# A change to a kernel

A Trainium2 kernel in raw Bass. Each change is traced through the code before it is run; then its result is given, and at the end why.

## The inputs

From the reference program:

~~~python
D_MODEL = 1024
BATCH = 1
SEQ = 1024
DEPTH = 2
DEC_BATCH = 8
DEC_SEQ = 8
PAST_LEN = 2048
PAGE_SIZE = 128
N_EVEN = (DEPTH + 1) // 2
N_ODD = DEPTH // 2
HEAD_DIM = 64
NSA_HEADS = 8
NSA_KV_HEADS = 2
NSA_GROUP = NSA_HEADS // NSA_KV_HEADS
CMP_BLOCK = 64
SEL_BLOCK = CMP_BLOCK
CMP_HIDDEN = 64
SEL_TOPK = 16
NSA_WINDOW = 512
SEL_FORCE = 1.0e4
SSM_HEADS = 8
SSM_HEAD_DIM = 64
SSM_D_INNER = SSM_HEADS * SSM_HEAD_DIM
SSM_GROUPS = 2
SSM_STATE = 128
SSM_CONV = 4
SSM_CHUNK = 128
SSM_CONV_DIM = SSM_D_INNER + 2 * SSM_GROUPS * SSM_STATE
SWA_HEADS = 16
SWA_KV_HEADS = 2
SWA_GROUP = SWA_HEADS // SWA_KV_HEADS
SWA_WINDOW = 128
FFN_HIDDEN = -(-8 * D_MODEL // (3 * 256)) * 256
Q_BLK = 128
RMS_EPS = 1e-6
NSA_WIDTH = NSA_HEADS * HEAD_DIM
NSA_KV_WIDTH = 2 * NSA_KV_HEADS * HEAD_DIM
EVEN_SPLITS = (NSA_WIDTH, NSA_KV_WIDTH, NSA_KV_WIDTH, NSA_KV_WIDTH, 3 * NSA_HEADS, SSM_D_INNER, SSM_CONV_DIM, SSM_HEADS)
EVEN_PROJ = sum(EVEN_SPLITS)
F32 = jnp.float32
~~~

The reference program's inputs, by name, type and shape:

~~~text
x_prompt: float32 [1, 1024, 1024]
x_sample: float32 [8, 8, 1024]
cache_nsa_cmp_kv: float32 [1, 160, 128, 2, 2, 64]
cache_nsa_slc_kv: float32 [1, 160, 128, 2, 2, 64]
state_nsa_win_kv: float32 [1, 8, 512, 2, 2, 64]
state_ssm: float32 [1, 8, 8, 64, 128]
state_ssm_conv: float32 [1, 8, 3, 1024]
state_swa_kv: float32 [1, 8, 128, 2, 2, 64]
page_table: int32 [8, 16]
norm_mix: float32 [2, 1024]
norm_ffn: float32 [2, 1024]
norm_final: float32 [1024]
w_in_even: float32 [1, 1024, 2848]
w_out_even: float32 [1, 1024, 1024]
cmp_pe_k: float32 [1, 64, 64]
cmp_w1_k: float32 [1, 64, 64, 64]
cmp_w2_k: float32 [1, 64, 64]
cmp_pe_v: float32 [1, 64, 64]
cmp_w1_v: float32 [1, 64, 64, 64]
cmp_w2_v: float32 [1, 64, 64]
ssm_conv_w: float32 [1, 4, 1024]
ssm_conv_b: float32 [1, 1024]
ssm_dt_bias: float32 [1, 8]
ssm_a_log: float32 [1, 8]
ssm_d: float32 [1, 8]
ssm_norm: float32 [1, 512]
w_in_odd: float32 [1, 1024, 1280]
w_out_odd: float32 [1, 1024, 1024]
swa_sinks: float32 [1, 16]
w_gate_up: float32 [2, 1024, 5632]
w_down: float32 [2, 2816, 1024]
~~~

## The kernel

This version passes the check below. Parts that the changes do not touch are left out, as marked.

~~~python
from contextlib import ExitStack
import numpy as np
import concourse.bass as bass
from concourse import mybir
F32 = mybir.dt.float32
F32R = mybir.dt.float32r
I32 = mybir.dt.int32
ALU = mybir.AluOpType
ACT = mybir.ActivationFunctionType
AX_X = mybir.AxisListType.X
P = 128
HALF = 64
D_MODEL = 1024
KC = D_MODEL // P
SEQ = 1024
NB = 8
DL = 8
TS = NB * DL
T = SEQ + TS
PT = SEQ // P
NT = PT + 1
PAST = 2048
PAGE = 128
NPAGE = PAST // PAGE
ALLPAGES = NB * NPAGE
HD = 64
G = 2
R0 = 4
R1 = 8
BLK = 64
NCB = PAST // BLK
PCB = SEQ // BLK
TOPK = 16
WIN0 = 512
# ... lines 35 to 45 left out
NEG = -1.0e30
# ... lines 47 to 50 left out
WSLOTS = 2
# ... lines 52 to 61 left out
LD = 8
STAGES = ["mix", "dec", "dense0", "swa", "swa_dec", "dense1"]
END = {name: 4 * (n + 1) for n, name in enumerate(STAGES)}
def slopes(n):
    return 2.0 ** (-8.0 * np.arange(1, n + 1) / n)
def constants():
# ... lines 68 to 75 left out
    dw = dist[:, SEQ - WIN0 - P:]
# ... lines 77 to 85 left out
    b2, g, r, t = p // 64, p // 32 % 2, p // 8 % 4, p % 8
# ... lines 87 to 89 left out
    dw = WIN0 + t[:, None] - np.arange(WIN0)[None]
    c["dec_win"] = np.where(dw <= WIN0, -sl[:, None] * dw, NEG)
    c["dec_cmp"] = -sl[:, None] * (PAST + t[:, None] - ((np.arange(NCB) + 1) * BLK - 1)[None])
    j = np.arange(TS)
    bp = np.arange(NB // 2)
# ... lines 95 to 102 stand in the diff
    g1, r1 = p // 64, p // 8 % 8
    sl1 = s1[g1 * R1 + r1]
    dw = WIN1 + t[:, None] - np.arange(WIN1)[None]
# ... lines 106 to 135 left out
        self.engine, self.sem, self.n = engine, sem, 0
# ... lines 137 to 140 left out
def build(nc, d, const):
    ctx = ExitStack()
    with ctx:
# ... lines 144 to 146 left out
        def sem(name):
            if name not in sems:
                sems[name] = ctx.enter_context(nc.semaphore(name))
            return sems[name]
        x0, h0, kv0, q0, z0, b0, w0 = 0, 8704, 17408, 24536, 28888, 33240, 42160
# ... lines 152 to 166 left out
        def at(start, *shape, parts=P):
            size = int(np.prod(shape))
            v = arena[0:parts, start:start + size]
            if len(shape) == 2:
                v = v.rearrange("p (a b) -> p a b", a=shape[0])
            if len(shape) == 3:
                v = v.rearrange("p (a b c) -> p a b c", a=shape[0], b=shape[1])
            if len(shape) == 4:
                v = v.rearrange("p (a b c e) -> p a b c e", a=shape[0], b=shape[1], c=shape[2])
            return v
        xT = at(x0, KC, T)
# ... lines 178 to 180 left out
        qT = at(q0, R0, T)
        zT = at(z0, R0, T)
        xbc = at(b0, XC, XW)
        xc = xbc[:, :, 0:T]
        oN = qT
# ... lines 186 to 194 left out
        ident = sb("ident", [P, P])
        ones = sb("ones", [P, P])
        cols = sb("cols", [P, 84])
# ... lines 198 to 211 left out
        qbd = sb("qbd", [P, NB, 64])
# ... lines 213 to 215 left out
        small = sb("small", [P, 64])
        ps = ctx.enter_context(nc.psum_tensor("ps", [P, 8, 512], F32))
        stage_end = sem("stage_end")
# ... lines 219 to 229 left out
        slc_pages = d["cache_nsa_slc_kv"][0].rearrange("n p a g e -> n p (a g e)")
# ... lines 231 to 289 left out
        DENSE0 = len(dense)
# ... lines 291 to 334 left out
        def gain(kind, l=0):
            return {"mix": KC * l, "ffn": 2 * KC + KC * l, "final": 4 * KC, "ssm": 5 * KC}[kind]
# ... lines 337 to 375 left out
        free_b = b0 + R0 * T
        loads = {
            "setup_in": [(rows84[0:16], d["norm_mix"].rearrange("l (c p) -> (l c) p", p=P)),
                         (rows84[16:32], d["norm_ffn"].rearrange("l (c p) -> (l c) p", p=P)),
                         (rows84[32:40], d["norm_final"].rearrange("(c p) -> c p", p=P)),
                         (rows84[40:44], d["ssm_norm"][0].rearrange("(c p) -> c p", p=P)),
                         (rows84[44:76], d["ssm_conv_w"][0].rearrange("k (c p) -> (k c) p", p=P)),
# ... lines 383 to 399 left out
        def load(e, name, after=None):
            if after:
                e.wait_ge(stage_end, END[after])
            for dst, src in loads[name]:
                e.dma_start(dst, src).then_inc(sem(name), 16)
        def loaded(e, name):
            e.wait_ge(sem(name), 16 * len(loads[name]))
# ... lines 407 to 416 left out
        rs_flat = rstd[:].rearrange("p a b -> p (a b)")[:, 0:T]
        PIECES = [("kv", m, i) for m in range(3) for i in range(NT)]
        for kind, units in (("x", XC), ("q", R0), ("z", R0)):
# ... lines 420 to 436 left out
        def step_wait(e, engine, name):
            e.wait_ge(sem(f"front_{engine}"), FRONT_STEPS[engine].index(name) + 1)
# ... lines 439 to 566 left out
            pe.wait_ge(sem("xc"), XC)
# ... lines 568 to 765 left out
            nc.scalar.activation(xc[:, c], acc[c % 2], ACT.Silu).then_inc(sem("xc"), 1)
# ... lines 767 to 778 left out
            pool.dma_start(d["x_spill"], xraw.rearrange("p c t -> p (c t)")).then_inc(sem("x_spilled"), 16)
# ... lines 780 to 817 left out
        def page_loads(e, pool_view, slot, first, count, semaphore):
            pages = [e.value_load(table[0:1, first + i:first + i + 1], min_val=0, max_val=159) for i in range(count)]
            for i, page in enumerate(pages):
                e.dma_start(slot(i), pool_view[bass.ds(page, 1)].rearrange("a p n -> p (a n)")).then_inc(semaphore, 16)
# ... lines 822 to 1053 left out
        def ssm_act(act, E, evict):
            def operands(c):
# ... lines 1056 to 1065 left out
                nc.scalar.activation(m_de[s][0:n], m_de[s][0:n], ACT.Exp).then_inc(sem("ssm_de"), 1)
                act.wait_ge(sem("ssm_min"), k + 1)
                nc.scalar.activation(m_seg[s][0:n, :, 0:n], m_seg[s][0:n, :, 0:n], ACT.Exp).then_inc(sem("ssm_l"), 1)
            operands(PT)
            evict(2)
            for b in range(NB):
# ... lines 1072 to 1074 left out
                nc.scalar.copy(s0t, ps[:, 4 * (1 - b % 2)]).then_inc(sem("s0t_ready"), 1)
# ... lines 1076 to 1078 left out
            for c in range(PT):
# ... lines 1080 to 1082 left out
                if c == 3:
                    step_wait(act, "dve", "kc_max")
                    nc.scalar.activation(sc, sc, ACT.Exp).then_inc(sem("front_act"), 1)
                evict(SSM_PIECES[c])
            piece_evicted(act, len(PIECES) - 1)
            for j in range(4):
                nc.scalar.activation(zT[:, j], zT[:, j], ACT.Silu).then_inc(sem("z_silu"), 1)
        def ssm_pool(pool, E):
# ... lines 1091 to 1094 left out
            step_wait(pool, "dve", "final")
            pool.dma_start(d["ssm_prompt"][0, 0].rearrange("(c h) e n -> (h e) c n", h=2),
                           s0t.rearrange("p (c n) -> p c n", c=4)).then_inc(sem("ssm_fin_stored"), 16)
# ... lines 1098 to 1102 left out
        loads["cmp_bias_in"] = [(bias_cmp, const["bias_cmp"].rearrange("p i h n -> p i (h n)")),
                                (cmp_diag, const["cmp_diag"].rearrange("p (r c) -> p r c", r=R0))]
        cm, cden = cst[:, 264:328], cst[:, 328:392]
        kS, kW = at(h0, 1, T)[:, 0], at(h0 + T, 1, T)[:, 0]
# ... lines 1107 to 1116 stand in the diff
        VA = HD + 2
        def v_ones(br, i, g):
            c = 256 * br + g * VA
            return kvt[:, i, c:c + HD + 1]
        def key_tiles(u):
            _, i, br = UNITS[u]
# ... lines 1123 to 1136 left out
        def attn_pool(pool, E):
            pool.wait_ge(stored, 16 * stores[0])
            pool.wait_ge(sem("kt_tr"), 2)
            for br in range(2):
                c = 256 * br
                for g in range(G):
                    E.chain(nc.gpsimd.tensor_copy(kvt[:, 0:PT, c + g * VA:c + g * VA + HD],
# ... lines 1144 to 1149 stand in the diff
                piece_evicted(pe, p)
            for k, (dst0, col) in enumerate(((0, 0), (3, 256))):
# ... lines 1152 to 1158 left out
            step_wait(pe, "dve", "kc_p")
# ... lines 1160 to 1162 left out
            pe.wait_ge(sem("kt_s"), 1)
            pe.wait_ge(sem("kt_w"), 1)
            n_units = len(UNITS)
            def score(u):
                r, i, br = UNITS[u]
                j0, n = key_tiles(u)
                big = n > 4 or u > 0 and key_tiles(u - 1)[1] > 4
                if u >= (1 if big else 2):
                    pe.wait_ge(sem("at_scored"), 2 * u if big else 2 * u - 2)
                for a in range(0, n * P, 512):
                    b = min(a + 512, n * P)
                    for g in range(G):
                        half = slice(g * HD, (g + 1) * HD)
                        mm = nc.tensor.matmul(scores(u, g)[:, a:b], qT[half, r, toks(i)],
                                              (kS, kW)[br][half, j0 * P + a:j0 * P + b], start=True, stop=True)
                mm.then_inc(sem("at_qk"), 1)
# ... lines 1179 to 1190 left out
            def values(u, g):
                r, i, br = UNITS[u]
                ri = u // 2
                pe.wait_ge(sem(f"at_copied{g}"), first_chunk[u + 1])
                if br == 0 and g == 0:
                    if ri == 0:
                        pe.wait_ge(sem("v_ones"), 4)
                        step_wait(pe, "dve", "pc")
                    if ri >= 2:
                        pe.wait_ge(sem("at_oT"), ri - 1)
                j0, n = key_tiles(u)
                c = (2 * br + g) * VA
                for j in range(n):
                    mm = nc.tensor.matmul(ps[:, 6 + ri % 2, c:c + HD + 1], pt2[u % 2][:, g, j], v_ones(br, j0 + j, g),
                                          start=j == 0, stop=j == n - 1)
                mm.then_inc(sem("at_pv"), 1)
            def mix(ri):
                r, i, _ = UNITS[2 * ri]
# ... lines 1209 to 1225 left out
            pe.wait_ge(sem("z_summed"), R0 - 1)
# ... lines 1227 to 1237 left out
        def attn_dve(dve, E):
# ... lines 1239 to 1241 left out
            v.tensor_tensor(vbd, ps[:, 2, 256:384].unsqueeze(1).to_broadcast([P, R0, P]), cmp_diag, ALU.mult)\
                .then_inc(sem("kt_s"), 1)
            step_wait(dve, "pe", "turned")
# ... lines 1245 to 1249 left out
            def score(u, g):
                _, i, br = UNITS[u]
                n = key_tiles(u)[1] * P
                bias = (bias_s, bias_w)[br]
                if g == 0:
                    dve.wait_ge(sem("at_qk"), u + 1)
                if u >= 3:
                    dve.wait_ge(sem(f"at_tr{g}"), first_chunk[u - 2])
                m = 2 * (u % 4) + g
                v.tensor_tensor_reduce(sp3[u % 3][:, g, 0:n], scores(u, g), bias[:, g, bias.shape[2] - n:], -1.0, -NEG,
                                       ALU.add, ALU.min, negm[:, m:m + 1]).then_inc(sem("at_scored"), 1)
            def finish(ri):
                r, i, _ = UNITS[2 * ri]
# ... lines 1263 to 1267 left out
                gt = gates[:, i].rearrange("p (g r k) -> p k g r", g=G, r=R0)[:, 1:3, :, r]
                ch(v.tensor_tensor(s4, s4, gt, ALU.mult))
                if ri >= 2:
# ... lines 1271 to 1277 stand in the diff
                    ch(v.tensor_scalar(bias_w, bias_w, 0.5, None, ALU.mult))
                for c in range(2):
# ... lines 1280 to 1285 left out
                if step in Z_STEPS:
                    j = Z_STEPS.index(step)
                    if j < R0:
                        dve.wait_ge(sem("z_silu"), j + 1)
# ... lines 1290 to 1305 stand in the diff
            n_units = len(UNITS)
            def expo(u, g):
# ... lines 1308 to 1312 left out
            def out(ri):
                r, i, _ = UNITS[2 * ri]
                act.wait_ge(sem("at_ot"), ri + 1)
                nc.scalar.copy(oN[:, r, toks(i)], ps[:, 6 + ri % 2, 384:512]).then_inc(sem("at_oT"), 1)
            for step in range(1, n_units + 5):
                for c in range(2):
                    if step <= n_units:
                        expo(step - 1, c)
                    if 2 <= step < n_units + 2 and c < len(chunks(step - 2)):
                        copy_chunk(act, nc.scalar.copy, step - 2, c, 1)
                if step >= 6 and step % 2 == 0:
                    out(step // 2 - 3)
# ... lines 1325 to 1380 stand in the diff
                part = slice(b % 2 * HD, (b % 2 + 1) * HD)
                nc.tensor.matmul(ps[part, 0, b // 2 * NCB:(b // 2 + 1) * NCB], qbd[:, b], kcT[:, b * NCB:(b + 1) * NCB],
                                 start=True, stop=True)
            for bp in range(NB // 2):
# ... lines 1385 to 1430 stand in the diff
                                else dw[:, i * P:(i + 1) * P]
                            mm = nc.tensor.transpose(bank[:, i * P:(i + 1) * P], src, ident[:])
                    else:
                        nc.tensor.transpose(bank[0:TS, 0:P], ds[:, NCB], ident[:])
# ... lines 1435 to 1556 stand in the diff
            for _ in range(count):
                n = E.dense
                E.dense += 1
                s = n % WSLOTS
                pool.wait_ge(wd_ready[s], wd_count[n])
                E.chain(nc.gpsimd.tensor_copy(w_hi[s], w_raw[s]))
                nc.gpsimd.tensor_tensor(w_lo[s], w_raw[s], w_hi[s].bitcast(F32), ALU.subtract).then_inc(w_split, 1)
# ... lines 1564 to 1570 left out
        def products(n, by_pass):
            kinds = ("hh", "hl", "lh")
# ... lines 1573 to 1575 left out
        def split_unit(pe, E, s, n, w_of, x_of, before=None, by_pass=False, midway=None):
# ... lines 1577 to 1603 left out
        def late_sums_pe(pe, E, tokens=False):
# ... lines 1605 to 1613 left out
        def sums_act(act, E):
            act.wait_ge(sem("sums"), E.after("sums", 2) + 1)
            E.chain(nc.scalar.activation(rs_flat[:, 0:SEQ], ps[:, 6:8].rearrange("p b c -> p (b c)"), ACT.Ln,
                                         scale=1.0 / D_MODEL, bias=eps_c[:]))
            nc.scalar.activation(rs_flat[:, 0:SEQ], rs_flat[:, 0:SEQ], ACT.Exp, scale=-0.5).then_inc(sem("rs_done"), 1)
            act.wait_ge(sem("sums"), E.count["sums"])
            E.chain(nc.scalar.activation(rs_flat[:, SEQ:], ps[:, 6, 0:TS], ACT.Ln, scale=1.0 / D_MODEL, bias=eps_c[:]))
            nc.scalar.activation(rs_flat[:, SEQ:], rs_flat[:, SEQ:], ACT.Exp, scale=-0.5).then_inc(sem("rs_done"), 1)
        def token_sums_act(act, E):
# ... lines 1623 to 1626 left out
            nc.scalar.activation(rtok[0:TS, PT:], rtok[0:TS, PT:], ACT.Exp, scale=-0.5).then_inc(sem("rtok_done"), 1)
        def residual_act(act, E, g0, split=True):
            for u in range(KC):
                act.wait_ge(sem("x_new"), E.after("x_new") + 1)
                g = cols[:, g0 + u:g0 + u + 1]
                nc.scalar.activation(h_hi[u] if split else spot_b[u], xT[:, u], ACT.Copy, scale=g)\
                    .then_inc(sem("h_hi" if split else "hg"), 1)
# ... lines 1634 to 1640 stand in the diff
                dve.wait_ge(sem("x_sq"), E.after("x_sq") + 1)
# ... lines 1642 to 1647 left out
            def low(u):
                dve.wait_ge(sem("h_hi"), E.after("h_hi") + 1)
                v.scalar_tensor_tensor(out=h_lo[u], in0=xT[:, u], scalar=cols[:, g0 + u:g0 + u + 1],
# ... lines 1651 to 1658 stand in the diff
                if g0 is not None:
# ... lines 1660 to 1681 left out
        def out_act(act, E, l):
            for k in range(KC):
                nc.scalar.copy(o_hi[l][k], o_of[l](k)).then_inc(sem("o_hi"), 1)
# ... lines 1685 to 2064 left out
        def _(pe):
            E = Engine(pe, nc.tensor, "pe")
            body = {"mix": (front_pe, attn_pe), "dec": (dec_pe,), "swa": (swa_pe,), "swa_dec": (swa_dec_pe,)}
# ... lines 2068 to 2079 left out
        def _(act):
            E = Engine(act, nc.scalar, "act")
            body = {"mix": (front_act, attn_act), "dec": (dec_act,), "swa": (swa_act,), "swa_dec": (swa_dec_act,)}
# ... lines 2083 to 2099 left out
        def _(dve):
            E = Engine(dve, nc.vector, "dve")
            body = {"mix": (front_dve, attn_dve), "dec": (dec_dve,), "swa": (swa_dve,), "swa_dec": (swa_dec_dve,)}
# ... lines 2103 to 2113 left out
                        store_copy(dve, lambda o, i, r: nc.vector.tensor_scalar(o, i, r, None, ALU.mult), 0)
                E.end_stage(name)
# ... lines 2116 to 2129 stand in the diff
            pool.wait_ge(stored, 16 * stores[0])
        @block.sync
        def _(sp):
            sent = [0]
            def weights(upto):
                while sent[0] < upto:
# ... lines 2136 to 2138 left out
                    for dst, src in panels[n](wp[n % SLOTS] if n else w_kv0):
                        sp.dma_start(dst, src).then_inc(w_ready[n % SLOTS], 16)
                    sent[0] += 1
            dense_sent = [0]
            def dense_weights(upto):
                while dense_sent[0] < upto:
                    n = dense_sent[0]
                    if n >= WSLOTS:
                        sp.wait_ge(*dense_done[n - WSLOTS])
                    w = w_raw[n % WSLOTS].rearrange("p (a b) -> p a b", a=KC)
                    for dst, src in dense[n](w):
# ... lines 2150 to 2165 stand in the diff
            dense_weights(len(dense))
            store_sp(sp)
# ... lines 2168 to 2170 left out
            sp.wait_ge(sem("ssm_fin_stored"), 16)
            sp.wait_ge(sem("s0_stored"), 16 * NB)
def kernel(**inputs):
# ... lines 2174 to 2176 left out
    arrays, d, const = {}, {}, {}
# ... lines 2178 to 2181 left out
    for name, a in constants().items():
        arrays[f"const_{name}"] = a
        const[name] = nc.dram_tensor(f"const_{name}", a.shape, mybir.dt.from_np(a.dtype), kind="ExternalInput").ap()
    for name, shape in OUTPUTS:
        d[name] = nc.dram_tensor(f"out_{name}", shape, F32, kind="ExternalOutput").ap()
    d["x_spill"] = nc.dram_tensor("x_spill", (P, KC * T), F32).ap()
# ... lines 2188 to 2190 left out
~~~

## The check

Each version is built for the chip and then run in the instruction-level simulator with its race detector on. The run must end, and the outputs must be finite and agree with the reference within bounds. A version can fail by a data race, a semaphore race, a deadlock, NaN or inf, wrong values, a read of memory that it has not written, or a refusal by the build. The simulator fills memory that was never written with NaN and refuses most reads of bytes that still belong to an earlier tile.

## Change 1, to the kernel above

~~~diff
--- before.py
+++ after.py
@@ -95,8 +95,10 @@
     own = (j // DL)[None, None] == (2 * bp[None, :, None] + b2[:, None, None])
     dn = t[:, None, None] - (j % DL)[None, None]
     c["dec_new"] = np.where(own & (dn >= 0), -sl[:, None, None] * dn, NEG)
-    q = 64 * b2 + 32 * g + t
-    c["over_heads"] = (q[:, None] == q[None, :]) * 1.0
+    row = 32 * np.arange(NB // 2)[:, None] + 16 * b2[None] + 8 * g[None] + t[None]
+    c["pair_sum"] = (96 + row[0][:, None] == np.arange(224)[None, :]) * 1.0
+    c["pair_back"] = (p[:, None, None] == row[None]).sum(1) * 1.0
+    c["pair_own"] = (p[:, None] // 32 == bp[None, :]) * 1.0
     c["earlier"] = np.broadcast_to(np.arange(NCB)[None, :] < np.arange(NCB)[:, None], (P, NCB, NCB)) * 1.0
     c["tok_rows"] = ((j[:, None, None]) == (DL * (2 * bp[None, :, None] + b2[None, None]) + t[None, None])) * 1.0
     c["gate_pick"] = ((np.arange(G * R0)[None, :] == (g * R0 + r)[:, None])[:, :, None] * np.ones(3)).reshape(P, 24)
@@ -1107,10 +1109,9 @@
         bias_s = at(h0 + 2 * T, G, SEQ)
         bias_w = at(h0 + 2 * T + 2048, G, WIN0 + P)
         sp3 = [at(s, G, SEQ) for s in (h0 + 2 * T + 3328, w0, w0 + 2048)]
-        pt2 = [at(s, G, PT, P) for s in (free_b + 1536, w0 + 4096)]
+        pt2 = [at(s, G, PT, P) for s in (40112, w0 + 4096)]
         ob = [at(h0 + 2 * T + 5376 + k * 256, 2, P) for k in range(2)]
-        after_s = free_b + 6208 + NPAGE * 256
-        knew = at(after_s + 144, 2, TS)
+        knew = at(16768, 2, TS)
         negm, scal = small[:, 0:8], small[:, 16:24]
         loads["bias_in"] = [(bias_s, const["bias_slc"]), (bias_w, const["bias_win"])]
         UNITS = [(r, i, br) for r in range(R0) for i in range(PT) for br in range(2)]
@@ -1144,6 +1145,12 @@
                                                   kvt[:, 0:PT, c + P + g * HD:c + P + (g + 1) * HD]))
                 for g in range(G):
                     nc.gpsimd.memset(kvt[:, 0:PT, c + g * VA + HD:c + g * VA + HD + 1], 1.0).then_inc(sem("v_ones"), 1)
+            pool.wait_ge(sem("kt_s"), 1)
+            for b in range(2):
+                window_load(pool, b)
+        def window_load(e, b):
+            e.dma_start(rw[b % 4], d["state_nsa_win_kv"][0, b].rearrange("(j p) a g e -> p j (a g e)", p=P))\
+                .then_inc(sem(f"win_in{b % 4}"), 16)
         def attn_pe(pe, E):
             step_wait(pe, "dve", "final")
             for p in range(len(PIECES) - 2, len(PIECES)):
@@ -1271,7 +1278,18 @@
                     dve.wait_ge(sem("at_ot"), ri - 1)
                 v.tensor_tensor(ob[ri % 2].rearrange("p b (g e) -> p (b g) e", g=G), got[:, :, 0:HD],
                                 s.unsqueeze(2).to_broadcast([P, 4, HD]), ALU.mult).then_inc(sem("at_o"), 1)
+            def new_rows():
+                dve.wait_ge(sem("kt_w"), 1)
+                v.tensor_copy(knew[:, 0], kS[:, SEQ:])
+                v.tensor_copy(knew[:, 1], kW[:, SEQ:])
+                ch(v.memset(qbd[:], 0.0))
+                for g in range(G):
+                    half = slice(g * HD, (g + 1) * HD)
+                    v.tensor_copy(qbd[half, :, g * 32:(g + 1) * 32].rearrange("p b (r t) -> p b r t", r=R0),
+                                  qT[half, :, SEQ:].rearrange("p r (b t) -> p b r t", b=NB))
             for step in range(n_units + 4):
+                if step == 28:
+                    new_rows()
                 if step < n_units and step and UNITS[step][1:] == (0, 0):
                     dve.wait_ge(sem("at_scored"), 2 * step)
                     v.tensor_scalar(bias_s, bias_s, 0.5, None, ALU.mult)
@@ -1290,16 +1308,9 @@
                         v.tensor_tensor(zT[:, j], zT[:, j], xc[:, j], ALU.mult).then_inc(sem("z_gated"), 1)
                     if j >= 2:
                         dve.wait_ge(sem("z_sq"), j)
-                        v.tensor_tensor(z_sum, z_sum, z_sq, ALU.add).then_inc(sem("z_summed"), 1)
-            v.tensor_copy(knew[:, 0], kS[:, SEQ:])
-            ch(v.tensor_copy(knew[:, 1], kW[:, SEQ:]))
-            ch(v.memset(qbd[:], 0.0))
-            for g in range(G):
-                half = slice(g * HD, (g + 1) * HD)
-                v.tensor_copy(qbd[half, :, g * 32:(g + 1) * 32].rearrange("p b (r t) -> p b r t", r=R0),
-                              qT[half, :, SEQ:].rearrange("p r (b t) -> p b r t", b=NB))
+                        v.tensor_tensor(z_sum, z_sum, xc[:, j - 1], ALU.add).then_inc(sem("z_summed"), 1)
         Z_STEPS = (8, 12, 16, 20, 24)
-        z_sum, z_sq = at(0, T, 1)[:, :, 0], at(T, T, 1)[:, :, 0]
+        z_sum = xc[:, 0]
         def attn_act(act, E):
             act.wait_ge(sem("kt_tr"), 2)
             nc.scalar.copy(kW, ps[:, 3:6].rearrange("p b c -> p (b c)")[:, 0:T]).then_inc(sem("kt_w"), 1)
@@ -1325,56 +1336,71 @@
                 if step - 2 in Z_STEPS[:R0]:
                     j = Z_STEPS.index(step - 2)
                     act.wait_ge(sem("z_gated"), j + 1)
-                    if j >= 2:
-                        act.wait_ge(sem("z_summed"), j - 1)
-                    nc.scalar.activation(z_sq if j else z_sum, zT[:, j], ACT.Square).then_inc(sem("z_sq"), 1)
+                    nc.scalar.activation(xc[:, j], zT[:, j], ACT.Square).then_inc(sem("z_sq"), 1)
             act.wait_ge(sem("z_total"), 1)
             for k, (a, b) in enumerate(SPLIT):
                 i = nc.scalar.activation(rs_flat[:, a:b], ps[:, k, 0:b - a], ACT.Ln, scale=1.0 / SX, bias=eps_c[:])
-            E.chain(i)
-            nc.scalar.activation(rs_flat, rs_flat, ACT.Exp, scale=-0.5)
-        rs_places = [at(o, NPAGE, 256) for o in (free_b + 6208, free_b + 2112, h0, h0 + 4096)]
-        rs = [rs_places[b % 4] for b in range(NB)]
-        ptx, pc = at(h0 + 8192, 3, P, parts=TS), at(h0 + 8576, NB // 2, NCB)
-        kts, ktw = at(kv0, NPAGE, P), at(kv0 + 2048, 4, P)
-        rw = [at(kv0 + 2560 + s * 1024, 4, 256) for s in range(2)]
-        dec_cmp, dec_blk = at(kv0 + 4608, 1, NCB)[:, 0], at(kv0 + 4640, 1, NCB)[:, 0]
-        dec_off, dec_new = at(kv0 + 4672, 1, BLK)[:, 0], at(kv0 + 4736, NB // 2, TS)
-        over, tok_rows = at(kv0 + 4992, 1, P)[:, 0], at(kv0 + 5120, NB // 2, P, parts=TS)
-        pick, dec_win = at(kv0 + 5632, 1, 24)[:, 0], at(kv0 + 5656, 1, WIN0)[:, 0]
-        pts, ptw = at(b0, NPAGE, P), at(b0 + 2048, 4, P)
-        dw = at(b0 + 2560, 1, WIN0 + TS)[:, 0]
-        earlier = at(b0 + 3136, 1, NCB * NCB)[:, 0]
-        imp, selb = at(b0 + 4160, NB // 2, NCB), at(after_s, NB // 2, NCB + 1)
-        grow = at(after_s + 132, NB // 2, 3)
-        ds = at(free_b, NCB + 1, BLK)
-        ra, rb = at(free_b, NCB, NCB), at(free_b + 1024, NCB, NCB)
+        SEQ_AT = (0, 18944, 34328, 42096, 4096)
+        SEQ_SLOT = (0, 1, 2, 3, 4, 0, 1, 2)
+        rs = [at(SEQ_AT[k], NPAGE, 256) for k in SEQ_SLOT]
+        rw = [at(o, 4, 256) for o in (23040, 38424, 16896, 17920)]
+        kt = [at(h0 + k * 2560, NPAGE + 4, P) for k in range(2)]
+        pts, ptx = at(13824, NPAGE + 4, P), at(16384, 3, P, parts=TS)
+        dec_cmp, dec_blk = at(24064, 1, NCB)[:, 0], at(24096, 1, NCB)[:, 0]
+        dec_off, pick = at(24128, 1, BLK)[:, 0], at(24192, 1, 24)[:, 0]
+        pair_own, grow = at(24216, 1, 4)[:, 0], at(24220, NB // 2, 3)
+        pc, selb = at(24232, NB // 2, NCB), at(24360, NB // 2, NCB + 1)
+        imp = at(24492, 1, NCB)[:, 0]
+        dec_new = at(39448, NB // 2, TS)
+        pair_sum, pair_back = at(39704, 1, 224)[:, 0], at(39928, 1, P)[:, 0]
+        tok_rows = at(16896, NB // 2, P, parts=TS)
+        ds, dw = at(46192, NCB + 1, BLK), at(b0, 1, WIN0 + TS)[:, 0]
+        dec_win, earlier = at(33816, 1, WIN0)[:, 0], at(13824, 1, NCB * NCB)[:, 0]
+        ra, rb = at(46192, NCB, NCB), at(47216, NCB, NCB)
+        sel_bd = at(b0, NB // 2, NCB)
         loads["dec_in"] = [(dec_cmp, const["dec_cmp"]), (dec_blk, const["dec_blk"]), (dec_off, const["dec_off"]),
-                           (dec_new, const["dec_new"]), (over, const["over_heads"]), (tok_rows, const["tok_rows"]),
-                           (pick, const["gate_pick"]), (dec_win, const["dec_win"]),
-                           (earlier, const["earlier"].rearrange("p a b -> p (a b)"))]
+                           (dec_new, const["dec_new"]), (pair_sum, const["pair_sum"]), (pair_back, const["pair_back"]),
+                           (pair_own, const["pair_own"]), (tok_rows, const["tok_rows"]), (pick, const["gate_pick"])]
+        loads["dec_late"] = [(earlier, const["earlier"].rearrange("p a b -> p (a b)")), (dec_win, const["dec_win"])]
         NEW_S = kvt[0:TS, PT, 0:256]
         NEW_W = kvt[0:TS, PT, 256:512]
-        dgroups = []
-        for bp in range(NB // 2):
-            for b in (2 * bp, 2 * bp + 1):
-                dgroups += [("k", bp, b, j) for j in range(4)] + [("kw", bp, b, 0)]
-            dgroups += [("p", bp, 0, j) for j in range(4)] + [("pw", bp, 0, 0), ("px", bp, 0, 0)]
+        dgroups = [("k", 0, j) for j in range(5)]
+        for b in range(NB):
+            if b + 1 < NB:
+                dgroups += [("k", b + 1, j) for j in range(5)]
+            if b % 2 and b > 1:
+                dgroups += [("p", b // 2 - 1, j) for j in range(6)]
+        dgroups += [("p", NB // 2 - 1, j) for j in range(6)]
+        def copied_by(kind, j):
+            return "dve" if kind == "p" and j % 2 == 0 else "act"
+        def group_copied(e, k):
+            name = copied_by(dgroups[k][0], dgroups[k][2])
+            e.wait_ge(sem(f"dt_cp_{name}"), sum(copied_by(o[0], o[2]) == name for o in dgroups[:k + 1]))
         def dec_sp(sp):
-            load(sp, "dec_in", "mix")
-            for bp in range(NB // 2):
-                if bp >= 2:
-                    sp.wait_ge(sem("dt_pv"), bp - 1)
-                for b in (2 * bp, 2 * bp + 1):
-                    dec_pages(sp, b)
-                if bp:
-                    sp.wait_ge(sem("dt_pv"), bp)
-                for b in (2 * bp, 2 * bp + 1):
-                    sp.dma_start(rw[b % 2], d["state_nsa_win_kv"][0, b].rearrange("(j p) a g e -> p j (a g e)", p=P))\
-                        .then_inc(sem(f"win_in{b % 2}"), 16)
+            step_wait(sp, "pe", "turned")
+            sp.wait_ge(sem("ssm_fin_stored"), 16)
+            dec_pages(sp, 0)
+            dec_pages(sp, 1)
+            sp.wait_ge(sem("kt_s"), 1)
+            load(sp, "dec_in")
+            sp.wait_ge(sem("z_summed"), R0 - 1)
+            dec_pages(sp, 2)
+            load(sp, "dec_late", "mix")
+            for b in range(3, NB):
+                if b == 5:
+                    sp.wait_ge(sem("dt_pv"), 1)
+                if b == 7:
+                    sp.wait_ge(sem("dt_pv"), 2)
+                dec_pages(sp, b)
         def dec_pages(sp, b):
             for j in range(0, NPAGE, LD):
-                page_loads(sp, slc_pages, lambda i: rs[b][:, j + i, :], b * NPAGE + j, LD, sem(f"seq_in{b % 4}"))
+                page_loads(sp, slc_pages, lambda i: rs[b][:, j + i, :], b * NPAGE + j, LD, sem(f"seq_in{SEQ_SLOT[b]}"))
+        def dec_pool(pool, E):
+            pool.wait_ge(sem("dt_c"), 1)
+            for b in range(2, NB):
+                if b >= 4 and b % 2 == 0:
+                    pool.wait_ge(sem("dt_pv"), b // 2 - 1)
+                window_load(pool, b)
         def dec_pe(pe, E):
             loaded(pe, "dec_in")
             for b in range(NB):
@@ -1385,46 +1411,37 @@
                 mm = nc.tensor.matmul(ps[:, 1, bp * 24:(bp + 1) * 24], tok_rows[:, bp], gates[0:TS, PT],
                                       start=True, stop=True)
             mm.then_inc(sem("dt_c"), 1)
-            pe.wait_ge(sem("dt_dve"), 2)
-            nc.tensor.matmul(ps[:, 2, 0:P], over, pc.rearrange("p b n -> p (b n)"), start=True, stop=True)\
-                .then_inc(sem("dt_c"), 1)
-            k = 0
-            def group(k):
+            done = [0]
+            def group(kind, b, j):
+                k = done[0]
+                assert dgroups[k] == (kind, b, j)
+                done[0] += 1
                 if k >= 2:
-                    pe.wait_ge(sem(f"dt_cp{k % 2}"), k // 2)
+                    group_copied(pe, k - 2)
                 return ps[:, 6 + k % 2]
-            def copied(k):
-                for j in (k - 1, k):
-                    pe.wait_ge(sem(f"dt_cp{j % 2}"), j // 2 + 1)
-            for bp in range(NB // 2):
-                for b2 in range(2):
-                    b = 2 * bp + b2
-                    pe.wait_ge(sem(f"seq_in{b % 4}"), 16 * NPAGE * (b // 4 + 1))
-                    pe.wait_ge(sem(f"win_in{b2}"), 16 * (bp + 1))
-                    for j in range(5):
-                        bank = group(k)
-                        k += 1
-                        for i in range(4):
-                            src = rs[b][:, 4 * j + i, 0:P] if j < 4 else rw[b2][:, i, 0:P]
-                            mm = nc.tensor.transpose(bank[:, i * P:(i + 1) * P], src, ident[:])
-                        mm.then_inc(sem("dt_tr"), 1)
-                    copied(k - 1)
-                    if b2 == 0:
-                        pe.wait_ge(sem("dt_dve"), 3)
-                        if bp:
-                            pe.wait_ge(sem("dt_out"), bp)
-                    part = slice(b2 * HD, (b2 + 1) * HD)
-                    for j in range(4):
-                        nc.tensor.matmul(ps[part, j], qbd[:, b], kts[:, 4 * j:4 * j + 4].rearrange("p a b -> p (a b)"),
-                                         start=True, stop=True)
-                    nc.tensor.matmul(ps[part, 4], qbd[:, b], ktw.rearrange("p a b -> p (a b)"), start=True, stop=True)
+            def turn_keys(b, j):
+                if j == 0:
+                    pe.wait_ge(sem(f"seq_in{SEQ_SLOT[b]}"), 16 * NPAGE * (1 + SEQ_SLOT[:b].count(SEQ_SLOT[b])))
+                if j == 4:
+                    pe.wait_ge(sem(f"win_in{b % 4}"), 16 * (b // 4 + 1))
+                bank = group("k", b, j)
+                for i in range(4):
+                    src = rs[b][:, 4 * j + i, 0:P] if j < 4 else rw[b % 4][:, i, 0:P]
+                    mm = nc.tensor.transpose(bank[:, i * P:(i + 1) * P], src, ident[:])
+                mm.then_inc(sem("dt_tr"), 1)
+            def score(b, j):
+                part = slice(b % 2 * HD, (b % 2 + 1) * HD)
+                group_copied(pe, dgroups.index(("k", b, j)))
+                nc.tensor.matmul(ps[part, j], qbd[:, b], kt[b % 2][:, 4 * j:4 * j + 4].rearrange("p a b -> p (a b)"),
+                                 start=True, stop=True)
+                if j == 4:
                     nc.tensor.matmul(ps[part, 5, 0:TS], qbd[:, b], knew[:, 0], start=True, stop=True)
                     nc.tensor.matmul(ps[part, 5, TS:2 * TS], qbd[:, b], knew[:, 1], start=True, stop=True)\
                         .then_inc(sem("dt_qk"), 1)
+            def values(bp):
                 pe.wait_ge(sem("dt_p"), bp + 1)
                 for j in range(6):
-                    bank = group(k)
-                    k += 1
+                    bank = group("p", bp, j)
                     if j < 5:
                         for i in range(4):
                             src = ds[:, 8 * j + 2 * i:8 * j + 2 * i + 2].rearrange("p a b -> p (a b)") if j < 4 \
@@ -1435,122 +1452,165 @@
                         nc.tensor.transpose(bank[0:TS, P:2 * P], dw[:, WIN0:], ident[:])
                         mm = nc.tensor.transpose(bank[0:NCB, 2 * P:3 * P], pc[:, bp], ident[:])
                     mm.then_inc(sem("dt_tr"), 1)
-                copied(k - 1)
-                for b2 in range(2):
-                    b = 2 * bp + b2
-                    c = slice(b2 * HD, (b2 + 1) * HD)
-                    out = ps[:, 5, P + b2 * HD:P + (b2 + 1) * HD]
+                if bp + 1 < NB // 2:
+                    pe.wait_ge(sem("dt_read"), 2 * bp + 3)
+                if bp:
+                    pe.wait_ge(sem("dt_out"), bp)
+                for k in (done[0] - 2, done[0] - 1):
+                    group_copied(pe, k)
+                for b in (2 * bp, 2 * bp + 1):
+                    c = slice(b % 2 * HD, (b % 2 + 1) * HD)
+                    out = ps[:, 5, P + b % 2 * HD:P + (b % 2 + 1) * HD]
                     nc.tensor.matmul(out, vc[:, b], ptx[0:NCB, 2, c], start=True, stop=False)
                     for j in range(NPAGE):
                         nc.tensor.matmul(out, rs[b][:, j, P:], pts[:, j, c], start=False, stop=False)
                     nc.tensor.matmul(out, NEW_S[:, P:], ptx[:, 0, c], start=False, stop=False)
                     for j in range(4):
-                        nc.tensor.matmul(out, rw[b2][:, j, P:], ptw[:, j, c], start=False, stop=False)
+                        nc.tensor.matmul(out, rw[b % 4][:, j, P:], pts[:, NPAGE + j, c], start=False, stop=False)
                     mm = nc.tensor.matmul(out, NEW_W[:, P:], ptx[:, 1, c], start=False, stop=True)
                 mm.then_inc(sem("dt_pv"), 1)
-        def dec_copies(e, copy, which, kinds, bp, b=None):
-            for k, (kind, gp, gb, j) in enumerate(dgroups):
-                if k % 2 != which or kind not in kinds or gp != bp or (b is not None and gb != b):
+            for j in range(5):
+                turn_keys(0, j)
+            pe.wait_ge(sem("dt_dve"), 2)
+            for bp in range(NB // 2):
+                mm = nc.tensor.matmul(ps[:, 5, 256:256 + NCB], pair_sum[:, 96 - 32 * bp:224 - 32 * bp], pc[:, bp],
+                                      start=bp == 0, stop=bp == NB // 2 - 1)
+            mm.then_inc(sem("dt_c"), 1)
+            for b in range(NB):
+                for j in range(5):
+                    if b + 1 < NB:
+                        turn_keys(b + 1, j)
+                    if j == 0 and b % 2 == 0 and b:
+                        pe.wait_ge(sem("dt_read"), b)
+                        if b >= 4:
+                            pe.wait_ge(sem("dt_out"), b // 2 - 1)
+                    if j == 4 and b == 0:
+                        pe.wait_ge(sem("dt_dve"), 3)
+                    score(b, j)
+                if b == 1:
+                    pe.wait_ge(sem("dt_dve"), 4)
+                    nc.tensor.matmul(ps[:, 5, 384:512], pair_back, sel_bd.rearrange("p b n -> p (b n)"), start=True, stop=True)\
+                        .then_inc(sem("dt_c"), 1)
+                if b % 2 and b > 1:
+                    values(b // 2 - 1)
+            values(NB // 2 - 1)
+        def copy_keys(act, b):
+            for j in range(5):
+                k = dgroups.index(("k", b, j))
+                act.wait_ge(sem("dt_tr"), k + 1)
+                if j == 0 and b >= 2:
+                    act.wait_ge(sem("dt_qk"), b - 1)
+                nc.scalar.copy(kt[b % 2][:, 4 * j:4 * j + 4], ps[:, 6 + k % 2].rearrange("p (a b) -> p a b", a=4))\
+                    .then_inc(sem("dt_cp_act"), 1)
+        def copy_probs(e, copy, which, bp):
+            for j in range(6):
+                if copied_by("p", j) != which:
                     continue
+                k = dgroups.index(("p", bp, j))
                 e.wait_ge(sem("dt_tr"), k + 1)
-                if kind[0] == "k" and gb:
-                    e.wait_ge(sem("dt_qk"), gb)
-                if kind[0] == "p" and bp:
+                if bp:
                     e.wait_ge(sem("dt_pv"), bp)
-                bank = ps[:, 6 + k % 2]
-                b4 = bank.rearrange("p (a b) -> p a b", a=4)
-                if kind == "k":
-                    i = copy(kts[:, 4 * j:4 * j + 4], b4)
-                elif kind == "kw":
-                    i = copy(ktw, b4)
-                elif kind == "p":
+                b4 = ps[:, 6 + k % 2].rearrange("p (a b) -> p a b", a=4)
+                if j < 5:
                     i = copy(pts[:, 4 * j:4 * j + 4], b4)
-                elif kind == "pw":
-                    i = copy(ptw, b4)
                 else:
                     copy(ptx[:, 0:2], b4[0:TS, 0:2])
-                    i = copy(ptx[0:NCB, 2], bank[0:NCB, 2 * P:3 * P])
-                i.then_inc(sem(f"dt_cp{which}"), 1)
+                    i = copy(ptx[0:NCB, 2], b4[0:NCB, 2])
+                i.then_inc(sem(f"dt_cp_{which}"), 1)
         def dec_act(act, E):
+            copy_keys(act, 0)
             act.wait_ge(sem("dt_dve"), 1)
             nc.scalar.activation(pc, pc, ACT.Exp).then_inc(sem("dt_ce"), 1)
+            copy_keys(act, 1)
+            copy_keys(act, 2)
+            nc.scalar.activation(rs_flat, rs_flat, ACT.Exp, scale=-0.5).then_inc(sem("dt_ce"), 1)
             for bp in range(NB // 2):
-                dec_copies(act, nc.scalar.copy, 1, ("k", "kw"), bp)
-                act.wait_ge(sem("dt_ms"), bp + 1)
+                if 2 * bp + 3 < NB:
+                    copy_keys(act, 2 * bp + 3)
+                act.wait_ge(sem("dt_m"), 2 * bp + 1)
                 nc.scalar.activation(ds, ds, ACT.Exp, scale=-1.0, bias=small[:, 0:1], accum_out=small[:, 2:3])
-                act.wait_ge(sem("dt_mw"), bp + 1)
+                act.wait_ge(sem("dt_m"), 2 * bp + 2)
                 nc.scalar.activation(dw, dw, ACT.Exp, bias=small[:, 1:2], accum_out=small[:, 3:4])\
                     .then_inc(sem("dt_e"), 1)
-                dec_copies(act, nc.scalar.copy, 1, ("p", "pw", "px"), bp)
+                if 2 * bp + 4 < NB:
+                    copy_keys(act, 2 * bp + 4)
+                copy_probs(act, nc.scalar.copy, "act", bp)
+                act.wait_ge(sem("dt_pv"), bp + 1)
+                for b in (2 * bp, 2 * bp + 1):
+                    for g in range(G):
+                        half = slice(g * HD, (g + 1) * HD)
+                        c = P + b % 2 * HD + g * 32
+                        t0 = SEQ + b * DL
+                        i = nc.scalar.copy(oN[half, :, t0:t0 + DL], ps[half, 5, c:c + 32].rearrange("p (r t) -> p r t", r=R0))
+                i.then_inc(sem("dt_out"), 1)
         def dec_dve(dve, E):
             v, ch = nc.vector, E.chain
             loaded(dve, "dec_in")
             dve.wait_ge(sem("dt_c"), 1)
             m4, d4 = small[:, 8:12], small[:, 12:16]
             gp = ra.rearrange("p a b -> p (a b)")[:, 0:96].rearrange("p (b n) -> p b n", b=4)
-            ch(v.tensor_tensor(gp, ps[:, 1, 0:96].rearrange("p (b n) -> p b n", b=4),
-                               pick.unsqueeze(1).to_broadcast([P, 4, 24]), ALU.mult))
-            ch(v.tensor_reduce(grow, gp.rearrange("p b (h k) -> p b k h", k=3), AX_X, ALU.add))
             ch(v.tensor_tensor(pc, ps[:, 0, 0:P].rearrange("p (b n) -> p b n", b=4),
                                dec_cmp.unsqueeze(1).to_broadcast([P, 4, NCB]), ALU.add))
             ch(v.tensor_reduce(m4, pc, AX_X, ALU.max))
+            v.tensor_tensor(gp, ps[:, 1, 0:96].rearrange("p (b n) -> p b n", b=4),
+                            pick.unsqueeze(1).to_broadcast([P, 4, 24]), ALU.mult)
             v.tensor_tensor(pc, pc, m4.unsqueeze(2).to_broadcast([P, 4, NCB]), ALU.subtract).then_inc(sem("dt_dve"), 1)
+            dve.wait_ge(sem("dt_dve"), 1)
+            v.tensor_reduce(grow, gp.rearrange("p b (h k) -> p b k h", k=3), AX_X, ALU.add)
             dve.wait_ge(sem("dt_ce"), 1)
             ch(v.tensor_reduce(d4, pc, AX_X, ALU.add))
             ch(v.reciprocal(d4, d4))
             v.tensor_tensor(pc, pc, d4.unsqueeze(2).to_broadcast([P, 4, NCB]), ALU.mult).then_inc(sem("dt_dve"), 1)
+            v.memset(selb[:, :, NCB:], 0.0)
             dve.wait_ge(sem("dt_c"), 2)
-            ch(v.tensor_copy(imp, ps[:, 2, 0:P].rearrange("p (b n) -> p b n", b=4)))
-            v.memset(selb[:, :, NCB:], 0.0)
-            v.tensor_tensor(pc, pc, grow[:, :, 0:1].to_broadcast([P, 4, NCB]), ALU.mult).then_inc(sem("dt_dve"), 1)
+            v.tensor_copy(imp, ps[:, 5, 256:256 + NCB]).then_inc(sem("dt_dve"), 1)
+            v.tensor_tensor(pc, pc, grow[:, :, 0:1].to_broadcast([P, 4, NCB]), ALU.mult)
             dve.wait_ge(sem("dt_dve"), 3)
-            def select(bp):
-                other = imp[:, bp].unsqueeze(1).to_broadcast([P, NCB, NCB])
-                this = imp[:, bp].unsqueeze(2).to_broadcast([P, NCB, NCB])
-                s = selb[:, bp, 0:NCB]
-                v.tensor_tensor(ra, other, this, ALU.is_gt)
-                ch(v.tensor_tensor(rb, other, this, ALU.is_equal))
-                ch(v.tensor_tensor(rb, rb, earlier.rearrange("p (a b) -> p a b", a=NCB), ALU.mult))
-                ch(v.tensor_tensor(ra, ra, rb, ALU.add))
-                ch(v.tensor_reduce(s, ra, AX_X, ALU.add))
-                ch(v.tensor_scalar(s, s, TOPK - 1.5, -NEG, ALU.is_lt, ALU.mult))
-                ch(v.tensor_scalar(s, s, NEG, None, ALU.add))
-                ch(v.tensor_tensor(s, s, dec_blk, ALU.add))
+            other = imp.unsqueeze(1).to_broadcast([P, NCB, NCB])
+            this = imp.unsqueeze(2).to_broadcast([P, NCB, NCB])
+            loaded(dve, "dec_late")
+            v.tensor_tensor(ra, other, this, ALU.is_gt)
+            ch(v.tensor_tensor(rb, other, this, ALU.is_equal))
+            ch(v.tensor_tensor(rb, rb, earlier.rearrange("p (a b) -> p a b", a=NCB), ALU.mult))
+            ch(v.tensor_tensor(ra, ra, rb, ALU.add))
+            ch(v.tensor_reduce(imp, ra, AX_X, ALU.add))
+            ch(v.tensor_scalar(imp, imp, TOPK - 0.5, None, ALU.is_lt))
+            v.tensor_tensor(sel_bd, imp.unsqueeze(1).to_broadcast([P, 4, NCB]),
+                            pair_own.unsqueeze(2).to_broadcast([P, 4, NCB]), ALU.mult).then_inc(sem("dt_dve"), 1)
             for bp in range(NB // 2):
-                dec_copies(dve, v.tensor_copy, 0, ("k", "kw"), bp)
+                dve.wait_ge(sem("dt_qk"), 2 * bp + 2)
                 if bp == 0:
-                    select(0)
-                dve.wait_ge(sem("dt_qk"), 2 * bp + 2)
+                    dve.wait_ge(sem("dt_c"), 3)
+                else:
+                    dve.wait_ge(sem("dt_tr"), dgroups.index(("p", bp - 1, 5)) + 1)
+                v.tensor_tensor(ds[:, NCB], ps[:, 5, 0:TS], dec_new[:, bp], ALU.add)
+                i = v.tensor_tensor(dw[:, WIN0:], ps[:, 5, TS:2 * TS], dec_new[:, bp], ALU.add)
+                if bp == 0:
+                    ch(i)
+                    i = v.tensor_scalar(selb[:, :, 0:NCB], ps[:, 5, 384:512].rearrange("p (b n) -> p b n", b=4), -NEG, NEG,
+                                        ALU.mult, ALU.add)
+                i.then_inc(sem("dt_read"), 1)
                 v.tensor_tensor(ds[:, 0:NCB], ps[:, 0:4].rearrange("p a (b c) -> p (a b) c", c=BLK),
                                 dec_off.unsqueeze(1).to_broadcast([P, NCB, BLK]), ALU.add)
-                v.tensor_tensor(ds[:, NCB], ps[:, 5, 0:TS], dec_new[:, bp], ALU.add)
-                v.tensor_tensor(dw[:, 0:WIN0], ps[:, 4], dec_win, ALU.add)
-                ch(v.tensor_tensor(dw[:, WIN0:], ps[:, 5, TS:2 * TS], dec_new[:, bp], ALU.add))
+                v.tensor_tensor(dw[:, 0:WIN0], ps[:, 4], dec_win, ALU.add).then_inc(sem("dt_read"), 1)
+                dve.wait_ge(sem("dt_read"), 2 * bp + 2)
+                if bp == 0:
+                    ch(v.tensor_tensor(selb[:, :, 0:NCB], selb[:, :, 0:NCB], dec_blk.unsqueeze(1).to_broadcast([P, 4, NCB]),
+                                       ALU.add))
                 v.tensor_tensor_reduce(ds, ds, selb[:, bp].unsqueeze(2).to_broadcast([P, NCB + 1, BLK]), -1.0, -NEG,
-                                       ALU.add, ALU.min, small[:, 0:1]).then_inc(sem("dt_ms"), 1)
+                                       ALU.add, ALU.min, small[:, 0:1]).then_inc(sem("dt_m"), 1)
                 ch(v.tensor_reduce(small[:, 1:2], dw, AX_X, ALU.max))
-                v.tensor_scalar(small[:, 1:2], small[:, 1:2], -1.0, None, ALU.mult).then_inc(sem("dt_mw"), 1)
+                v.tensor_scalar(small[:, 1:2], small[:, 1:2], -1.0, None, ALU.mult).then_inc(sem("dt_m"), 1)
+                if bp == 0:
+                    dve.wait_ge(sem("dt_ce"), 2)
+                v.scalar_tensor_tensor(out=zT[:, bp], in0=zT[:, bp], in1=rs_flat, scalar=cols[:, gain("ssm") + bp:gain("ssm") + bp + 1],
+                                       op0=ALU.mult, op1=ALU.mult)
                 dve.wait_ge(sem("dt_e"), bp + 1)
                 ch(v.reciprocal(small[:, 4:6], small[:, 2:4]))
                 ch(v.tensor_tensor(small[:, 4:6], small[:, 4:6], grow[:, bp, 1:3], ALU.mult))
                 v.tensor_scalar(ds, ds, small[:, 4:5], None, ALU.mult)
                 v.tensor_scalar(dw, dw, small[:, 5:6], None, ALU.mult).then_inc(sem("dt_p"), 1)
-                dec_copies(dve, v.tensor_copy, 0, ("p", "pw", "px"), bp)
-                if bp + 1 < NB // 2:
-                    for which in range(2):
-                        dve.wait_ge(sem(f"dt_cp{which}"), 8 * (bp + 1))
-                    select(bp + 1)
-                v.scalar_tensor_tensor(out=zT[:, bp], in0=zT[:, bp], in1=rs_flat, scalar=cols[:, gain("ssm") + bp:gain("ssm") + bp + 1],
-                                       op0=ALU.mult, op1=ALU.mult)
-                dve.wait_ge(sem("dt_pv"), bp + 1)
-                for b2 in range(2):
-                    for g in range(G):
-                        half = slice(g * HD, (g + 1) * HD)
-                        c = P + b2 * HD + g * 32
-                        t0 = SEQ + (2 * bp + b2) * DL
-                        i = v.tensor_copy(oN[half, :, t0:t0 + DL],
-                                          ps[half, 5, c:c + 32].rearrange("p (r t) -> p r t", r=R0))
-                i.then_inc(sem("dt_out"), 1)
+                copy_probs(dve, v.tensor_copy, "dve", bp)
         N_FFN = sum(e - f + D_MODEL // down_cols(f, e) for f, e in FGROUPS)
         YB = (4, 0, 2)
         def split_weights(pool, E, count):
@@ -1634,7 +1694,7 @@
                 if u >= 2:
                     act.wait_ge(sem("acc_added"), E.after("acc_added") + 1)
                 nc.scalar.activation(sq_part if u else acc_sq, xT[:, u], ACT.Square).then_inc(sem("x_sq"), 1)
-        X_BACK = (0, 3)
+        X_BACK = ((0, 1), (1, 4), (4, KC))
         def residual_dve(dve, E, g0=None, split=True, at_once=False, back=False):
             v = nc.vector
             def add_square(u):
@@ -1651,8 +1711,8 @@
                                        in1=h_hi[u].bitcast(F32), op0=ALU.mult, op1=ALU.subtract).then_inc(sem("h_lo"), 1)
             for u in range(KC):
                 E.unit_wait(u % 2)
-                if back and u in X_BACK:
-                    dve.wait_ge(sem("x_back"), 16 * (X_BACK.index(u) + 1))
+                if back and u in [a for a, _ in X_BACK]:
+                    dve.wait_ge(sem("x_back"), 16 * ([a for a, _ in X_BACK].index(u) + 1))
                 for j, (a, b) in enumerate(SPLIT):
                     i = v.tensor_tensor(xT[:, u, a:b], xT[:, u, a:b], ps[:, 3 * (u % 2) + j, 0:b - a], ALU.add)
                 i.then_inc(unit_free[u % 2], 1)
@@ -2116,14 +2176,16 @@
         @block.gpsimd
         def _(pool):
             E = Engine(pool, nc.gpsimd, "pool")
-            body = {"mix": (front_pool, attn_pool), "swa": (swa_pool,)}
+            body = {"mix": (front_pool, attn_pool), "dec": (dec_pool,), "swa": (swa_pool,)}
             for name in STAGES:
                 for part in body.get(name, ()):
                     part(pool, E)
-                if name in ("dec", "swa_dec"):
+                if name == "dec":
+                    split_weights(pool, E, 1)
+                if name == "dense0":
+                    split_weights(pool, E, DENSE0 - 1)
+                if name == "swa_dec":
                     split_weights(pool, E, WSLOTS)
-                if name == "dense0":
-                    split_weights(pool, E, DENSE0 - WSLOTS)
                 if name == "dense1":
                     split_weights(pool, E, len(dense) - DENSE0 - WSLOTS)
                 E.end_stage(name)
@@ -2150,16 +2212,15 @@
                         sp.dma_start(dst, src).then_inc(wd_ready[n % WSLOTS], 16)
                     dense_sent[0] += 1
             front_sp(sp, weights)
-            sp.wait_ge(stage_end, END["mix"])
-            sp.dma_start(xT[:, 0:X_BACK[1]], d["x_spill"].rearrange("p (c t) -> p c t", c=KC)[:, 0:X_BACK[1]])\
-                .then_inc(sem("x_back"), 16)
             dec_sp(sp)
-            sp.wait_ge(sem("dt_pv"), NB // 2 - 1)
+            dense_weights(1)
+            sp.wait_ge(stage_end, END["dec"])
             dense_weights(WSLOTS)
-            sp.wait_ge(stage_end, END["dec"])
-            sp.wait_ge(sem("x_back"), 16)
-            sp.dma_start(xT[:, X_BACK[1]:], d["x_spill"].rearrange("p (c t) -> p c t", c=KC)[:, X_BACK[1]:])\
-                .then_inc(sem("x_back"), 16)
+            for k, (a, b) in enumerate(X_BACK):
+                if k:
+                    sp.wait_ge(sem("x_back"), 16 * k)
+                sp.dma_start(xT[:, a:b], d["x_spill"].rearrange("p (c t) -> p c t", c=KC)[:, a:b])\
+                    .then_inc(sem("x_back"), 16)
             dense_weights(DENSE0 + WSLOTS)
             sp.wait_ge(stage_end, END["dense0"])
             load(sp, "layer1_in")
~~~

### Trace

1. The diff in order.
   - Constants: `over_heads` goes; `pair_sum`, `pair_back`, `pair_own` come.
   - Attention layout: `pt2[0]` moves to 40112, `knew` to 16768.
   - `attn_pool` starts window loads 0 and 1 after `kt_s`.
   - `attn_dve` builds `knew` and `qbd` at step 28. Squares of z go into `xc[:, j]`, with `z_sum = xc[:, 0]`.
   - `attn_act` drops a `z_summed` wait; the `rs_flat` Exp moves to `dec_act`.
   - The decode stage gets a new layout, five page slots, four window slots, a new PE order, one shared selection, new `dt_*` counts, and `oN` copies on ACT.
   - `X_BACK` becomes three pieces, loaded after `dec`. Weight splits move between stages.

2. z chain. Does ACT overwrite `xc[:, j]` while DVE still needs it? DVE does `zT[:, j] *= xc[:, j]` and increments `z_gated`; ACT waits for `j + 1`, then writes the square. At j=2 DVE waits `z_sq` 2 and adds `xc[:, 1]`; at j=4 it waits 4 and adds `xc[:, 3]`. The dropped `z_summed` wait guarded the single shared `z_sq` buffer, and there are now separate ones. Successive adds to `z_sum` lie four steps apart, with waits on `at_tr` between them that follow later DVE scores. The order holds.

3. Attention-time addresses. The rows of `h0` give kS 8704, kW 9792, bias_s 10880 to 12928, bias_w to 14208, sp3[0] to 16256, ob to 16768, then `knew` to 16896. `tok_rows` takes 16896 to 17408, and rw[2] shares that start. Does the window load for b=2 overwrite it early? `dec_pool` waits `dt_c` 1, incremented by the last `tok_rows` matmul. `pt2[0]` is 40112 to 42160, and `pair_back` ends at 40056. No overlap.

4. Page slots. Slot 2 is 34328 to 38424, loaded after `z_summed` 3. With b0 = 33240 and 8920 words for eight rows, a row is 1115 words, so `xc[:, 0]` ends at 34328: `z_sum` survives and rows 1 to 3 are finished. Slots 3 (42096) and 4 (4096) load after `load(sp, "dec_late", "mix")`. Slot 0 is reused by b=5 and slot 1 by b=6, after `dt_pv` 1 (pair 0 finished); slot 2 by b=7 after `dt_pv` 2. PE waits 16*16*(1+count): 256, then 512 for b=5. The definitions of `kvt`, `gates`, `vbd` and `s0t` are left out, so their distance from 18944 to 24524 cannot be read. Nothing printed shows a clash.

5. Windows. b=4 and 5 wait `dt_pv` 1, b=6 and 7 wait 2; `win_in{b % 4}` reaches 16 then 32. PE waits for `16 * (b // 4 + 1)`. Consistent.

6. Group order. PE turns keys of 0, then interleaves b+1 with scores of b, and for odd b > 1 values(b//2 - 1). This matches `dgroups`: k0, k1, k2, k3, p0, k4, k5, p1, k6, k7, p2, p3. ACT copies keys 0, 1, 2; at bp=0 3, then 4 after the exps, then its share of p0. Key 4 follows p0 on PE, while ACT issues `copy_keys(act, 4)` before `copy_probs(act, ..., 0)`?

7. Test of that. At bp=0 ACT does copy_keys(3), the exps, then `if 2 * bp + 4 < NB: copy_keys(act, 4)`, then p0. PE iterates b=3: inside its loop it runs `turn_keys(4, j)` before `values(0)`, since values comes after the loop over j. `dgroups` at b=3 likewise appends k(4) before p0. Step 6's listing is corrected: k0 to k4, p0, k5, k6, p1, k7, p2, p3. ACT's order for bp=1 is k5, k6, p1; for bp=2 k7, p2. It agrees, so no cycle appears there.

8. Waits around bank 5. `pair_sum` writes columns 256 to 288; DVE copies `imp` and increments `dt_dve` 3; score(0, 4) waits 3. `pair_back` writes after `dt_dve` 4; DVE waits `dt_qk` 2 and `dt_c` 3 before reading. values(0) waits `dt_read` 3, which is the next pair's bank-5 read. ACT's `oN` copy waits `dt_pv`, and PE waits `dt_out` before scores of b=4. The Trainium skill's PSUM page says two engines on one bank and quadrant collide; these waits separate them.

9. Overlays. `sel_bd` and `dw` both start at b0: DVE writes `dw` only after `dt_c` 3, when PE has read `sel_bd`. `earlier` lies under `pts`, but `pts` is written after `dt_p`, well after selection. `ra` and `rb` end at 48240, inside the area ending 48304; `ds` fills it exactly.

10. Routing matrices. For partition p, `row[0]` is 16*b2 + 8*g + t. The slice of `pair_sum` starts at 96 - 32*bp, so output row is row[0] + 32*bp: heads r are summed into 128 distinct rows. `pair_back` with `sel_bd` returns sel[32*bp + row0(m), n] to row m. `-NEG, NEG` with mult, add maps 1 to 0 and 0 to -1e30. Routing is right.

11. The selection itself. `ra` counts, for block a, blocks with a larger score plus equal earlier ones; self is excluded by the strict `earlier`. Ranks run 0 to 31. The old line kept `s < TOPK - 1.5` = 14.5, ranks 0 to 14: 15 past blocks. The new line is `v.tensor_scalar(imp, imp, TOPK - 0.5, None, ALU.is_lt)`, 15.5, ranks 0 to 15: 16 past blocks. Is there something that takes the extra one back? `selb[:, :, NCB:]` is still memset to 0.0, so block 32, the new tokens' own block, is always kept. Reference `SEL_TOPK` is 16 and the passing code had 15 + 1. Now it is 16 + 1. `dec_blk` is the same constant and the rank count is the same. Nothing compensates.

12. Effect. Every decode row of each group attends to 64 keys that should be at -1e30. Softmax over about 960 past keys gains 64 more with finite bias, so the selected branch changes for all eight sequences and flows through `oN` to the decode outputs. All values stay finite.

13. Weighing. The printed semaphores, overlays and bank waits hold; unseen layout lines leave a small doubt. The threshold fault happens on every schedule. The forecast is that the run ends and the decode outputs disagree with the reference.

Verdict before the run: it gives wrong values (chance of passing: 8 in 100).

### Result

The version deadlocked.

~~~text
DeadlockException: Deadlock detected!
simulate(): machine quiescent with 17 timeline(s) still parked — deadlock:
  core 0 I-18390: parked on SemWait { wait: SyncWait { sync_type: semaphore, id: 171, ant_name: Some("dt_tr"), wait_mode: sem_ge_imm, wait_value: Some(25), wait_reg: None }, receive_overhead_ns: 8 }
  core 0 I-20724: parked on SemWait { wait: SyncWait { sync_type: semaphore, id: 171, ant_name: Some("dt_tr"), wait_mode: sem_ge_imm, wait_value: Some(26), wait_reg: None }, receive_overhead_ns: 7 }
[cut]
~~~

## Trying a fix

`dgroups` numbers keys 4 as groups 20 to 24 and p0 as 25 to 30. So `dt_tr` 25 is ACT's wait for `("k", 4, 4)`, and 26 is DVE's for `("p", 0, 0)`; the other parked timelines are cut. PE stops in `turn_keys(4, 4)`, which waits for `win_in0` 32. `dec_pool` loads that window only after `dt_pv` 1, set by `values(0)`, which the new PE order places after that turn. Window 6, `dt_pv` 2 and `values(1)` form the same cycle. The slot's old values must be used first, so only the order can give way: scores of b, values, then keys b+1, matched in `dgroups` and ACT. A further window slot would rest on left-out addresses. Step 11's separate fault, 16 past blocks instead of 15, is mended too.

~~~diff
--- before.py
+++ after.py
@@ -1367,8 +1367,8 @@
         dgroups = [("k", 0, j) for j in range(5)]
         for b in range(NB):
+            if b % 2 and b > 1:
+                dgroups += [("p", b // 2 - 1, j) for j in range(6)]
             if b + 1 < NB:
                 dgroups += [("k", b + 1, j) for j in range(5)]
-            if b % 2 and b > 1:
-                dgroups += [("p", b // 2 - 1, j) for j in range(6)]
         dgroups += [("p", NB // 2 - 1, j) for j in range(6)]
         def copied_by(kind, j):
@@ -1479,5 +1479,5 @@
             for b in range(NB):
                 for j in range(5):
-                    if b + 1 < NB:
+                    if b + 1 < NB and (b % 2 == 0 or b == 1):
                         turn_keys(b + 1, j)
                     if j == 0 and b % 2 == 0 and b:
@@ -1494,4 +1494,7 @@
                 if b % 2 and b > 1:
                     values(b // 2 - 1)
+                    if b + 1 < NB:
+                        for j in range(5):
+                            turn_keys(b + 1, j)
             values(NB // 2 - 1)
         def copy_keys(act, b):
@@ -1533,7 +1536,7 @@
                 nc.scalar.activation(dw, dw, ACT.Exp, bias=small[:, 1:2], accum_out=small[:, 3:4])\
                     .then_inc(sem("dt_e"), 1)
+                copy_probs(act, nc.scalar.copy, "act", bp)
                 if 2 * bp + 4 < NB:
                     copy_keys(act, 2 * bp + 4)
-                copy_probs(act, nc.scalar.copy, "act", bp)
                 act.wait_ge(sem("dt_pv"), bp + 1)
                 for b in (2 * bp, 2 * bp + 1):
@@ -1575,5 +1578,5 @@
             ch(v.tensor_tensor(ra, ra, rb, ALU.add))
             ch(v.tensor_reduce(imp, ra, AX_X, ALU.add))
-            ch(v.tensor_scalar(imp, imp, TOPK - 0.5, None, ALU.is_lt))
+            ch(v.tensor_scalar(imp, imp, TOPK - 1.5, None, ALU.is_lt))
             v.tensor_tensor(sel_bd, imp.unsqueeze(1).to_broadcast([P, 4, NCB]),
                             pair_own.unsqueeze(2).to_broadcast([P, 4, NCB]), ALU.mult).then_inc(sem("dt_dve"), 1)
~~~

`values(0)` and `values(1)` now raise `dt_pv` before PE needs windows 4 and 6. Their `dt_read` 3 and 5 follow scores 3 and 5, already issued, and `dt_out` follows key copies that no longer wait on it. PE and ACT keep the order of `dgroups`, so the counts agree. The threshold again keeps 15 past blocks and the new one. The remaining risk is a race or overlap in left-out layout that the early stop hid; passing is likelier than not. Chance of passing: 77 in 100.

The patched version passed the check.

The pass confirms that putting values ahead of keys 4 and 6 cures the deadlock; no chip ran it. It over-orders: of the turns of keys 4 and 6, only j=4 needed to move. "Only the order can give way" is false: a further window slot would also break the cycle, though its place rests on left-out addresses. "No longer wait on it" is false: those copies never waited on `dt_out`. The threshold hunk undoes part of the change; "separate fault" is unproven.

## Why change 1 failed

A wait can pass only if the increments it needs come from work that does not itself depend on that wait, by program order or through other waits. Here a window's reload waits for a release that lies, in PE's program order, behind PE's own wait for that reload. The old kernel turned a pair's keys only after the previous pair's values, so its releases came first.

A chip would hang too: the Trainium skill's page on debugging hangs lists unsatisfiable semaphore waits as a cause.

The trace in hindsight. Step 5 went wrong. It compared counts ("b=4 and 5 wait `dt_pv` 1", "`win_in{b % 4}` reaches 16 then 32") and closed with "Consistent", assuming that the release comes before PE needs window 4. Step 7 then established that `turn_keys(4, j)` runs before `values(0)`, but drew only a conclusion about ACT's copy order. Joining the two shows the cycle. `dec_sp` was a hint: its pages have five slots and make b=5, not b=4, wait for `dt_pv` 1. Step 6 misplaced keys 4 and 6; step 7 corrected that. Step 13's "The printed semaphores, overlays and bank waits hold" repeats the error of step 5, and its forecast that the run ends was false for the same reason.

The rank count in step 11 is right: `TOPK - 0.5` keeps one past block more than the old threshold. The forecast of wrong values does not follow from that alone. The trace established neither the reference's selection rule nor that the extra block moves an output beyond the bounds. The failing run stopped before any comparison, and the patched version has the old threshold, so its pass shows only that this threshold is accepted, not that the other is a fault.

To carry over. When a change moves a consumer ahead of earlier work, as key turning was moved ahead of `values` here, check for every reused slot that the release its reload waits for does not itself depend on the consumer's wait on that reload, by program order or through other waits; matching final counts do not show this.
